# A change to a kernel

A Trainium2 kernel in raw Bass. Each change is traced through the code before it is run; then its result is given, and at the end why.

## The inputs

From the reference program:

~~~python
D_MODEL = 1024
BATCH = 1
SEQ = 512
DEPTH = 1
CHUNK = 64
GMLP_BLOCK = 128
GMLP_WIDTH = D_MODEL
GMLP_GROUPS = 8
GMLP_GROUP_DIM = GMLP_WIDTH // GMLP_GROUPS
MLSTM_HEADS = 4
MLSTM_HEAD_DIM = 256
MLSTM_WIDTH = MLSTM_HEADS * MLSTM_HEAD_DIM
CONV_K = 4
FFN_DIM = 4 * D_MODEL
EPS = 1e-6
OFF_U = 0
OFF_V = OFF_U + GMLP_WIDTH
OFF_Q = OFF_V + GMLP_WIDTH
OFF_K = OFF_Q + MLSTM_WIDTH
OFF_MV = OFF_K + MLSTM_WIDTH
OFF_O = OFF_MV + MLSTM_WIDTH
OFF_I = OFF_O + MLSTM_WIDTH
OFF_F = OFF_I + MLSTM_HEADS
OFF_GA = OFF_F + MLSTM_HEADS
OFF_GB = OFF_GA + D_MODEL
IN_COLS = OFF_GB + D_MODEL
_first_inputs = first_inputs
_narrow_inputs = first_inputs
DEPTH_2 = 2
HEAD_DIM = 64
A_HEADS = 4
DILATED_PATTERNS = ((128, 1), (512, 4), (2048, 16))
WIN_BLOCK = 64
B_HEADS = 8
MLA_Q_LORA = 384
MLA_KV_LORA = 256
MLA_NOPE = 64
MLA_ROPE = 32
MLA_V = 64
ROPE_THETA = 10000.0
C_HEADS = 4
DIFF_QK = 32
DIFF_V = 64
D_FF = 2816
QUERY_BLOCK = 128
NEG_INF = -1e30
def setup_inputs(seed=0):
    out = dict(first_inputs(seed))
    for name, value in second_inputs(seed + 1).items():
        if name != "x":
            out[name + "_2"] = value
    return out
def setup_inputs(seed=0):
    import zlib
    import numpy as np
    out = dict(_drawn_inputs(seed))
    spreads = {}
    factors = {'conv_b': 6.487,
     'ffn1_norm_2': 8.0,
     'mix_norm_2': 8.0,
     'mla_q_norm_2': 8.0,
     'mla_w_uq_2': 5.788,
     'mla_kv_norm_2': 8.0,
     'diff_lambda_q1_2': 8.0,
     'diff_lambda_k1_2': 8.0,
     'diff_lambda_q2_2': 8.0,
     'diff_lambda_k2_2': 8.0,
     'diff_head_norm_2': 41.789,
     'ffn2_norm_2': 8.0,
     'final_norm_2': 8.061}
    for name, (base, spread) in spreads.items():
        noise = np.random.default_rng([zlib.crc32(name.encode()), seed]).standard_normal(out[name].shape)
        drawn = base * np.exp(spread * noise) if base else spread * noise
        out[name] = __import__('jax').numpy.asarray(drawn.astype(out[name].dtype))
    for name, factor in factors.items():
        out[name] = (out[name] * factor).astype(out[name].dtype)
    return out
~~~

## The kernel

This version passes the check below. Parts that the changes do not touch are left out, as marked.

~~~python
import math
from contextlib import ExitStack
import numpy as np
import concourse.bass as bass
from concourse import mybir
F32 = mybir.dt.float32
I32 = mybir.dt.int32
ACT = mybir.ActivationFunctionType
ALU = mybir.AluOpType
AX_X = mybir.AxisListType.X
P = 128
S = 512
ST = S // P
D = 1024
DT = D // P
# ... lines 16 to 21 left out
CONV_K = 4
# ... lines 23 to 25 left out
A_HEADS, B_HEADS, C_HEADS = 4, 8, 4
NOPE, ROPE = 64, 32
Q_TILES, KV_TILES = 3, 2
SCALE_A = 64.0**-0.5
SCALE_B = (NOPE + ROPE) ** -0.5
# ... lines 31 to 34 left out
WINDOW_PATTERNS = ((128, 1), (512, 4), (2048, 16))
# ... lines 36 to 38 left out
UNIT = P
def each(name, n, first=0):
# ... lines 41 to 55 left out
SHAPES = {"u": (8, 16, 8, 8), "ga": (8, 16, 8, 8), "qk": (8, 16, 16, 8), "o": (8, 16, 8, 8),
# ... lines 57 to 120 left out
Q_IN, KV_IN, PE_IN, QC_IN, KC_IN, QA_IN, KA_IN = 0, 3, 5, 6, 8, 10, 12
def build(nc: bass.Bass, A: dict, out: bass.AP):
    with ExitStack() as ctx:
# ... lines 124 to 126 left out
        def sem(name):
            if name not in names:
                names[name] = ctx.enter_context(nc.semaphore(name))
            return names[name]
        h = sb("h", [P, DT, S])
        xn = sb("xn", [P, DT, S])
# ... lines 133 to 140 left out
        ps = ctx.enter_context(nc.psum_tensor("ps", [P, 8, S], F32))
        ident, swap, ones = consts[:, IDENT, :], consts[:, SWAP, :], consts[:, ONES, :]
        def part(at, tiles, width=S):
# ... lines 144 to 168 left out
        ssq = sb("ssq", [P, S])
# ... lines 170 to 179 left out
        proj = part(0, 14)
        v_ac = part(7168, ST)
        v_b = part(9216, ST)
        q_b = part(11264, B_HEADS)
        k_b = part(15360, B_HEADS)
        probs = part(19456, 6)
        qr = xn[:, 2:4, :]
        def bias_a(n):
            at = (4, 6, 0)[n % 3]
            return xn[:, at:at + 2, :]
        head_tmp = xn[:, 4:6, :]
        spread_inv = proj[:, 4:6, :]
# ... lines 192 to 194 left out
        tmp2 = part(22528, 4)
# ... lines 196 to 204 left out
        def chunk(name, c, it, per_it, layer):
            at = CHUNK_AT[name, it * per_it + c]
            return at % RING, at // RING + layer * (LAYER_CHUNKS // RING)
        def bank(name, t, it, per_it, layer):
            at = TILE0[name] + t
            return at % BANKS, at // BANKS + it * (per_it // BANKS) + layer * (LAYER_TILES // BANKS)
# ... lines 211 to 213 left out
        def wait_chunk(pe, name, c, it=0, per_it=0, layer=0):
            slot, before = chunk(name, c, it, per_it, layer)
            pe.wait_ge(sem(f"landed{slot}"), 16 * before + 16)
        def wait_bank(pe, name, t, it=0, per_it=0, layer=0):
            b, before = bank(name, t, it, per_it, layer)
            wait(pe, f"evacuated{b}", before)
        def wait_evacuated(eng, name, t, it=0, per_it=0, layer=0):
            b, before = bank(name, t, it, per_it, layer)
            eng.wait_ge(sem(f"evacuated{b}"), before + 1)
        def evacuated_count(name, t, layer=0):
# ... lines 224 to 227 left out
        def bank_ap(name, t):
            return ps[:, (TILE0[name] + t) % BANKS, :]
# ... lines 230 to 233 left out
        def steps(eng, total, per_body, body, peel=0):
            full = total // per_body
            for it in range(full):
                body(it, range(per_body))
            if total % per_body:
                body(full, range(total % per_body))
        def wait_tile(eng, name, u, it=0, layer=0):
            K, upc, total, per = SHAPES[name]
            it, u = it + u // per, u % per
            unit = u * K + K - 1
            if (unit + 1) % upc == 0:
                slot, before = chunk(name, unit // upc, it, per * K // upc, layer)
                eng.wait_ge(sem(f"used{slot}"), before + 1)
            else:
# ... lines 248 to 254 stand in the diff
                for u in places:
                    for k in range(K):
                        unit = u * K + k
                        if unit % upc == 0:
                            wait_chunk(pe, name, unit // upc, it, per_chunks, layer)
                        if k == 0:
                            wait_bank(pe, name, u, it, per, layer)
                        if ready is not None and u == 0:
                            pe.wait_ge(*ready(k))
                        slot = chunk(name, unit // upc, it, per_chunks, layer)[0]
                        w = ring[:, slot, (unit % upc) * UNIT:(unit % upc + 1) * UNIT]
                        mm = nc.tensor.matmul(bank_ap(name, u), w, moving(k), start=(k == 0), stop=(k == K - 1))
                        if (unit + 1) % upc == 0:
# ... lines 268 to 273 stand in the diff
                wait_chunk(pe, name, 2 * half + c, layer=layer)
            for st in range(ST):
                wait_bank(pe, name, tile_base + st, layer=layer)
                for k in range(DT):
                    slot = chunk(name, 2 * half + k // 4, 0, 0, layer)[0]
                    w = ring[:, slot, (k % 4) * S:(k % 4 + 1) * S]
                    mm = nc.tensor.matmul(bank_ap(name, tile_base + st), xn[:, k, st * P:(st + 1) * P], w,
# ... lines 281 to 283 left out
                    elif k == DT - 1:
                        mm.then_inc(sem(f"{name}_tile"), 1)
        def wait_token_tile(eng, name, half, st, layer=0, halves=2):
# ... lines 287 to 294 left out
        def norm_at(j, layer):
            return (j, SQUARES[j]) if j < 3 else (j + 5 * layer, 24 + SQ_LAYER[j - 3] + SQ_PER_LAYER * layer)
        N_LAST = 3 + 5 * LAYERS
        def sq_parity(j, t):
            return ((SQUARES[j] if j < 3 else 24 + SQ_LAYER[j - 3] if j < 8 else 0) + t) % 2
        def act_square(act, q, slot_buf, src):
            wait(act, "sq_added", q - 1)
            nc.scalar.activation(slot_buf, src, ACT.Square).then_inc(sem("sq_made"), 1)
        def dve_add_square(dve, q, slot_buf):
            dve.wait_ge(sem("sq_made"), q + 1)
# ... lines 305 to 315 stand in the diff
            dve.wait_ge(sem("nrm_sum"), n + 1)
            nc.vector.tensor_scalar(nrm[:, 0, :], ps[:, 7, 0:ST], 1.0 / width, EPS, ALU.mult, ALU.add)
            dve.drain()
            nc.vector.reciprocal(nrm[:, 1, :], nrm[:, 0, :]).then_inc(sem("nrm_recip"), 1)
            dve.wait_ge(sem("nrm_root"), n + 1)
            for st in range(ST):
                last = nc.vector.tensor_scalar(ssq[:, st * P:(st + 1) * P], ident, nrm[:, 2, st:st + 1], None,
                                               ALU.mult)
            last.then_inc(sem("nrm_diag"), 1)
            dve.wait_ge(sem("nrm_scale"), n + 1)
            nc.vector.memset(ssq[:, :], 0.0)
            dve.drain()
        def act_norm(act, n):
            act.wait_ge(sem("nrm_recip"), n + 1)
            nc.scalar.activation(nrm[:, 2, :], nrm[:, 1, :], ACT.Sqrt).then_inc(sem("nrm_root"), 1)
        def scaled(dve, dst, src, gain, name):
            nc.vector.scalar_tensor_tensor(dst, src, gain, ps[:, 6, :], ALU.mult, ALU.mult)\
                .then_inc(sem(name), 1)
        block = ctx.enter_context(nc.Block())
        @block.sync
        def _(sp):
            def load_one(name, src, units, total, layer):
                for c in range(total):
                    slot, before = chunk(name, c, 0, 0, layer)
                    wait(sp, f"used{slot}", before)
                    nc.sync.dma_start(ring[:, slot, 0:units * UNIT], src[layer * total + c, :, :])\
# ... lines 342 to 354 left out
            for layer in range(LAYERS):
# ... lines 356 to 358 left out
                load_one("in_v", A["w_in_v"], 16, 2, layer)
                load_one("uq", A["w_uq"], 9, 2, layer)
# ... lines 361 to 368 left out
        def _(pool):
# ... lines 370 to 387 left out
            def window(layer, n):
                if n > 2:
                    pool.wait_ge(sem("minima"), UNITS_2 * layer + 2 * (n - 3) + 2)
                nc.gpsimd.dma_start(bias_a(n), A["log_c"][n, :, :, :]).then_inc(sem(f"windows{n % 3}"), 16)
# ... lines 392 to 396 left out
            for layer in range(LAYERS):
                pool.wait_ge(sem("xn_m"), DT * layer + 1)
                for tiles in (q_b, k_b):
                    nc.gpsimd.memset(tiles[96:128, 0:B_HEADS:2, :], 0.0).then_inc(sem("zeros"), 1)
                    nc.gpsimd.memset(tiles[0:32, 1:B_HEADS:2, :], 0.0).then_inc(sem("zeros"), 1)
                pool.wait_ge(sem("roped"), 3 * layer + 1)
                for hd in range(B_HEADS):
                    at = 32 if hd % 2 else 64
                    nc.gpsimd.dma_start(k_b[at:at + 32, hd, :], proj[at:at + 32, PE_IN, :]).then_inc(sem("k_placed"), 16)
                wait_evacuated(pool, "in_v", ST - 1, layer=layer)
                for n in range(3):
                    window(layer, n)
                pool.wait_ge(sem("zeros"), 4 * layer + 4)
                for n in range(3):
                    bias(layer, n)
                for t in range(2):
                    pool.wait_ge(sem("roped"), 3 * layer + 2 + t)
                    for hd in range(4 * t, 4 * t + 4):
# ... lines 415 to 422 stand in the diff
            pe.wait_ge(sem("in_consts"), 16)
            pe_norm(pe, 0, 8)
            def ada_columns(g, tiles, bank):
                pe.wait_ge(sem("ada_summed"), g + 1)
# ... lines 427 to 433 left out
            for k in range(DT):
# ... lines 435 to 437 left out
                mm = nc.tensor.matmul(ps[0:36, 5, :], wif[:, k, :], xn[:, k, :], start=(k == 0), stop=(k == DT - 1))
# ... lines 439 to 441 left out
            pe_product(pe, "u", lambda k: xn[:, k, :])
# ... lines 443 to 447 left out
            for g in range(GROUPS):
                wait_bank(pe, "mix", g)
                pe.wait_ge(sem("v_normed"), ST)
                for nb in range(ST):
                    mm = nc.tensor.matmul(bank_ap("mix", g)[:, nb * P:(nb + 1) * P], v_tok[:, nb, g * P:(g + 1) * P],
                                          ws_t[:, g, :], start=True, stop=True)
                mm.then_inc(sem("mix_tile"), 1)
            pe_product(pe, "ga", lambda k: xn[:, k, :])
# ... lines 456 to 466 left out
            pe_product(pe, "qk", lambda k: xn[:, k, :])
# ... lines 468 to 470 left out
            pe_product(pe, "o", lambda k: xn[:, k, :])
            pe_product(pe, "gb", lambda k: xn[:, k, :])
# ... lines 473 to 475 left out
            def cell_scores(hd):
                for j in range(ST):
                    t = ST * hd + j
                    wait_bank(pe, "cell", t)
                    for v in range(VT):
                        mm = nc.tensor.matmul(bank_ap("cell", t)[:, 0:S - j * P],
# ... lines 482 to 514 left out
            pe_product(pe, "out1", lambda k: merged[:, k, :])
            pe_norm(pe, 1, 16)
            pe.wait_ge(sem("xn2"), DT)
            pe_product(pe, "ff1", lambda k: xn[:, k, :])
            pe.wait_ge(sem("ff1_squared3"), FF_TILES // 4)
            pe_product(pe, "ff2", lambda k: hid1[:, k, :])
            pe_norm(pe, 2, 24)
            def seven(name, pair, chunks, chunk0, layer, operand, first, number, chunk_number):
                bank0 = 4 * (number % 2)
                homes = {"a": (3, 0), "e": (0, 0), "b": (0, 1), "g": (1, 0), "d": (1, 1), "c": (2, 0), "f": (2, 1)}
                order = "aefcdbg" if first else "aebdgcf"
                opened = set()
                wait(pe, "pair_taken", number - 1)
                for n, quads in enumerate(chunks):
                    c = chunk0 + n
                    slot = chunk(name, c, 0, 0, layer)[0]
                    width, last_chunk = len(quads) * UNIT, n == len(chunks) - 1
                    wait_chunk(pe, name, c, layer=layer)
                    for product in order:
# ... lines 534 to 537 left out
                        for i, quad in enumerate(quads):
                            place = {"a": 0, "e": 1, "g": 3}.get(product)
                            if place is not None:
                                w = ring[:, slot, place * width + i * UNIT:place * width + (i + 1) * UNIT]
                            else:
                                j = {"d": 0, "b": 1, "c": 2, "f": 3}[product]
                                w = sums[:, (chunk_number + n) % 2, j * width + i * UNIT:j * width + (i + 1) * UNIT]
                            if first:
# ... lines 546 to 551 left out
                        elif product == order[-1]:
# ... lines 553 to 562 left out
            def up_operand(product, q):
                return {"a": xn[:, q, 0:HALF], "e": xn[:, q + 4, 0:HALF], "f": xn[:, q + 4, HALF:S],
                        "d": xn[:, q, HALF:S], "c": xn_t[:, 0, q, :], "b": xn_t[:, 1, q, :],
# ... lines 566 to 570 left out
            def ffn(name, down, normed, n, last_sq, layer):
                pe_norm(pe, n, last_sq)
# ... lines 573 to 575 left out
                for p in range(DOWN_PAIRS):
                    seven(down, p, DOWN_QUADS, 3 * p, layer, down_operand, p == 0, at * FFN_PAIRS + F_TILES + p,
                          at * FFN_CHUNKS + F_TILES + 3 * p)
            for layer in range(LAYERS):
                n, q = norm_at(3, layer)
# ... lines 581 to 598 stand in the diff
                for t in range(4):
                    wait_bank(pe, "uk", t, layer=layer)
                    for k in range(KV_TILES):
                        w = ring[:, slot, (t * KV_TILES + k) * UNIT:(t * KV_TILES + k + 1) * UNIT]
                        mm = nc.tensor.matmul(bank_ap("uk", t), w, proj[:, KV_IN + k, :], start=(k == 0),
                                              stop=(k == KV_TILES - 1))
                    mm.then_inc(sem("uk_tile"), 1)
                for t in range(ST):
                    wait_bank(pe, "uv", t, layer=layer)
                    for k in range(KV_TILES):
                        w = ring[:, slot, (8 + 4 * k) * UNIT:(12 + 4 * k) * UNIT]
# ... lines 610 to 620 stand in the diff
                        for t in range(ST):
                            wait_evacuated(pe, "uv", t, layer=layer)
                    if n > 1:
                        name = "exps" if step(n - 2)[0] == "B" else "minima"
# ... lines 625 to 630 left out
                    for u in range(2):
                        if kind == "A":
                            r = slice(64 * u, 64 * u + 64)
                            q, k = proj[r, QA_IN + g, qs], proj[r, KA_IN + g, :]
                        elif kind == "C":
                            r = slice(64 * (g % 2) + 32 * u, 64 * (g % 2) + 32 * u + 32)
                            q, k = proj[r, QC_IN + g // 2, qs], proj[r, KC_IN + g // 2, :]
                        else:
                            q, k = q_b[:, 2 * g + u, qs], k_b[:, 2 * g + u, :]
# ... lines 640 to 654 left out
                def weigh(j):
# ... lines 656 to 659 left out
                    for kt in range(ST):
                        for u in range(2):
                            if kind == "A":
                                v = v_ac[:, kt, 64 * (2 * g + u):64 * (2 * g + u) + 64]
                            elif kind == "C":
# ... lines 665 to 683 left out
                for n in range(ATT_STEPS + 6):
# ... lines 685 to 688 left out
                    if pair_ending(n - 3) is not None:
                        weigh(pair_ending(n - 3))
                    if head_pair(n - 6) is not None:
# ... lines 692 to 700 left out
        def _(act):
# ... lines 702 to 731 left out
            nc.scalar.activation(rows[:, 5, :], rows[:, 5, :], ACT.Exp, scale=-1.0).then_inc(sem("rows_ready"), 1)
# ... lines 733 to 737 left out
            for n in range(2 * HEADS):
                act.wait_ge(sem("spread"), n + 1)
                dst = (neg_m, e_mt)[n % 2]
                nc.scalar.activation(dst[:, n // 2, :], ps[:, 4 + n % 2, :], ACT.Copy).then_inc(sem("spread_read"), 1)
# ... lines 742 to 745 left out
            for half in range(2):
                for st in range(ST):
                    t = ST * half + st
                    wait_token_tile(act, "mv", half, st)
                    nc.scalar.activation(mv[:, st, half * S:(half + 1) * S], bank_ap("mv", t), ACT.Copy)\
                        .then_inc(evacuated("mv", t), 1)
            for t in range(8):
                wait_tile(act, "o", t)
                nc.scalar.activation(so[:, t, :], bank_ap("o", t), ACT.Sigmoid).then_inc(evacuated("o", t), 1)
            for t in range(8):
                wait_tile(act, "gb", t)
                wait(act, "gb_used", t - 3)
                nc.scalar.activation(tmp[:, t % 4, :], bank_ap("gb", t), ACT.Sigmoid)\
# ... lines 759 to 774 left out
            for t in range(DT):
                wait_evacuated(act, "out1", t)
                act_square(act, SQUARES[1] + t, tmp[:, t % 2, :], h[:, t, :])
            act_norm(act, 1)
            for k in range(DT):
                act.wait_ge(sem("scaled2"), k + 1)
                nc.scalar.activation(xn[:, k, :], xn[:, k, :], ACT.Identity, bias=mod[:, 24 + k:25 + k])\
                    .then_inc(sem("xn2"), 1)
            def ff1(it, places):
                for u in places:
                    wait_tile(act, "ff1", u, it)
                    wait(act, f"ff1_squared{u % 4}", it * 2 + u // 4)
                    nc.scalar.activation(tmp[:, u % 4, :], bank_ap("ff1", u), ACT.Relu)\
                        .then_inc(evacuated("ff1", u), 1)
                    if it == 0 and u in (4, 6):
# ... lines 790 to 794 left out
            def ff2(it, places):
                for u in places:
                    wait_evacuated(act, "ff2", u, it, 4)
                    act_square(act, SQUARES[2] + it * 4 + u, tmp[:, u % 2, :], h[:, it * 4 + u, :])
            steps(nc.scalar, 8, 4, ff2)
            act_norm(act, 2)
            for t in range(DT):
                act.wait_ge(sem("block1"), t + 1)
                act_square(act, 24 + t, tmp2[:, t % 2, :], h[:, t, :])
            def take_first(number):
                act.wait_ge(sem("pair_a"), number + 1)
                wait(act, "pair_taken", number)
                nc.scalar.activation(gate_w[:, 2, :], ps[:, 4 * (number % 2) + 3, 0:HALF], ACT.Copy)\
                    .then_inc(sem("first_taken"), 1)
            def ffn(name, down, base_q, layer):
# ... lines 810 to 815 left out
                for p in range(DOWN_PAIRS):
                    take_first(at * FFN_PAIRS + F_TILES + p)
                    for u in (2 * p, 2 * p + 1):
                        act.wait_ge(sem("h_made"), DT * at + u + 1)
                        act_square(act, base_q + u, down_sq[:, u % 2, :], h[:, u, :])
            for layer in range(LAYERS):
# ... lines 822 to 848 stand in the diff
                    nc.scalar.activation(k_b[0:64, 2 * t, :], bank_ap("uk", t)[0:64], ACT.Copy)
                    nc.scalar.activation(k_b[64:128, 2 * t + 1, :], bank_ap("uk", t)[64:128], ACT.Copy)\
                        .then_inc(evacuated("uk", t), 1)
                for t in range(ST):
                    if t < ST - 1:
# ... lines 854 to 857 left out
                    nc.scalar.activation(v_b[:, t, :], bank_ap("uv", t), ACT.Copy).then_inc(evacuated("uv", t), 1)
                def exps(n):
                    kind, g, i = step(n)
                    j = pair_of(n)
                    for u in range(2):
# ... lines 863 to 869 left out
                        nc.scalar.activation(dst, ps[:, 2 * (n % 2) + u, :] if kind == "B" else dst, ACT.Exp,
                                             bias=minima[:, unit % 8:unit % 8 + 1], scale=1.0 if kind == "B" else -1.0,
                                             accum_out=total).then_inc(sem("exps"), 1)
                def turned(n):
# ... lines 874 to 878 left out
                    nc.scalar.activation(dst, ps[:, 4, :].rearrange("p (t s) -> p t s", t=ST), ACT.Copy)\
                        .then_inc(sem("copied4"), 1)
                def spread(j):
                    act.wait_ge(sem("turned4"), TURNS[0] * layer + TURN["norm", j] + 1)
                    wait(act, "mixed", 8 * layer + j - 1)
                    nc.scalar.activation(spread_inv[:, j % 2, :], ps[:, 4, :], ACT.Copy).then_inc(sem("copied4"), 1)
# ... lines 885 to 890 left out
                for n in range(ATT_STEPS + 7):
# ... lines 892 to 895 left out
                    if pair_ending(n - 3) is not None:
                        spread(pair_ending(n - 3))
                    if head_pair(n - 5) is not None:
                        head_square(head_pair(n - 5))
                    if head_pair(n - 7) is not None:
                        head_root(head_pair(n - 7))
                n, q = norm_at(7, layer)
                for t in range(DT):
                    wait_evacuated(act, "out2", t, layer=layer)
                    act_square(act, q + t, tmp2[:, sq_parity(7, t), :], h[:, t, :])
                act_norm(act, n)
                ffn("up_b", "down_b", norm_at(3, layer + 1)[1], layer)
            act_norm(act, N_LAST)
        @block.vector
        def _(dve):
            nc.vector.memset(ssq[:, :], 0.0)
            def ada_chunk(g, k):
# ... lines 913 to 916 left out
                if k == 0:
                    last = nc.vector.tensor_scalar(ada_sum[g], w, cact[:, 0:1], None, ALU.mult)
                else:
                    last = nc.vector.scalar_tensor_tensor(ada_sum[g], w, cact[:, k:k + 1], ada_sum[g], ALU.mult, ALU.add)
                last.then_inc(sem(f"used{slot}"), 1)
# ... lines 922 to 924 left out
            def ada_take(count, bank, at, n):
                dve.wait_ge(sem("ada_columns"), count)
                first = at % 16
# ... lines 928 to 1023 left out
            for t in range(16):
# ... lines 1025 to 1031 left out
                for back in range(1, CONV_K):
                    dve.drain()
                    last = nc.vector.scalar_tensor_tensor(acc[:, back:S], src[:, 0:S - back], tap(CONV_K - 1 - back),
                                                          acc[:, back:S], ALU.mult, ALU.add)
                last.then_inc(evacuated("qk", t % 8), 1)
# ... lines 1037 to 1153 left out
            def ff1(it, places):
                for u in places:
                    wait_evacuated(dve, "ff1", u, it, 8)
# ... lines 1157 to 1169 left out
            def ff2(it, places):
                for u in places:
                    wait_tile(dve, "ff2", u, it)
# ... lines 1173 to 1183 left out
            def col(name, n=0):
                return lcols[:, COL2[name] + n:COL2[name] + n + 1]
            def weight_sums(name, c, quads, layer, chunk_number):
                slot, before = chunk(name, c, 0, 0, layer)
                width = len(quads) * UNIT
# ... lines 1189 to 1223 left out
            def operand_sums(b11, b12, b21, b22, t3, t2, t4, ready):
                nc.vector.tensor_tensor(t3, b22, b12, ALU.subtract).then_inc(*ready[0])
                dve.drain()
                nc.vector.tensor_tensor(b12, b12, b11, ALU.subtract).then_inc(*ready[1])
                dve.drain()
                nc.vector.tensor_tensor(t2, b22, b12, ALU.subtract).then_inc(*ready[2])
                dve.drain()
                nc.vector.tensor_tensor(t4, b21, t2, ALU.subtract).then_inc(*ready[3])
                dve.drain()
            def ffn(name, down, normed, gain, n, base_q, layer):
                at = 2 * layer + (name == "up_b")
                chunk0 = at * FFN_CHUNKS
                def next_sums(c):
                    if c < F_TILES:
                        weight_sums(name, c, UP_QUADS[0], layer, chunk0 + c)
                    elif c < FFN_CHUNKS:
                        weight_sums(down, c - F_TILES, DOWN_QUADS[(c - F_TILES) % 3], layer, chunk0 + c)
                next_sums(0)
                dve_norm(dve, n, D)
                for k in range(DT):
                    scaled(dve, xn[:, k, :], h[:, k, :], col(gain, k), normed)
                dve.drain()
                operand_sums(xn[:, 0:4, 0:HALF], xn[:, 0:4, HALF:S], xn[:, 4:8, 0:HALF], xn[:, 4:8, HALF:S],
# ... lines 1247 to 1267 left out
                for p in range(DOWN_PAIRS):
# ... lines 1269 to 1276 left out
                    for u in (2 * p, 2 * p + 1):
                        dve_add_square(dve, base_q + u, down_sq[:, u % 2, :])
            for layer in range(LAYERS):
                dve.drain()
                nc.vector.tensor_copy(lcols[:, :], cols[:, bass.ds(N_COLS_1 + layer * N_COLS_2, N_COLS_2)])
                dve.drain()
                ffn("up_a", "down_a", "xn_a", "ffn_a", norm_at(3, layer)[0], norm_at(4, layer)[1], layer)
# ... lines 1284 to 1290 stand in the diff
                        at = COL1[by[0]] + by[1]
                        last = nc.vector.tensor_scalar(proj[:, t, :], bank_ap("in", t), cols[:, at:at + 1], None, ALU.mult)
                    else:
                        last = nc.vector.tensor_copy(proj[:, t, :], bank_ap("in", t))
                    last.then_inc(evacuated("in", t), 1)
                def rope(dst, count):
                    dve.wait_ge(sem("swapped"), count)
                    nc.vector.tensor_tensor(tmp2[:, 2, :], ps[:, 5, :], sin_t, ALU.mult)
# ... lines 1299 to 1314 stand in the diff
                    kind, g, i = step(n)
                    dve.wait_ge(sem("scores"), ATT_STEPS * layer + n + 1)
                    for u in range(2):
                        unit = 2 * n + u
                        src, out_min = ps[:, 2 * (n % 2) + u, :], minima[:, unit % 8:unit % 8 + 1]
                        if kind == "A":
                            dve.wait_ge(sem("biases"), 2 * ST * layer + n + 1)
                            last = nc.vector.tensor_tensor_reduce(probs[:, unit % 6, :], src, bias_a(n)[:, u, :],
                                                                  SLOPES[2 * (2 * g + u)], 3.0e38, ALU.add, ALU.min, out_min)
                        elif kind == "C":
                            last = nc.vector.tensor_tensor_reduce(probs[:, unit % 6, :], src, dist[:, i, :],
                                                                  SLOPES[2 * g + 1], 3.0e38, ALU.add, ALU.min, out_min)
                        else:
                            last = nc.vector.tensor_reduce(out_min, src, AX_X, ALU.max, negate=True)
                        last.then_inc(sem("minima"), 1)
                def join(n):
# ... lines 1331 to 1336 left out
                    nc.vector.scalar_tensor_tensor(by, one, col("neg_lam"), inv, ALU.mult, ALU.mult)
                    dve.drain()
                    first, second = probs[:, 2 * n % 6, :], probs[:, (2 * n + 1) % 6, :]
                    nc.vector.scalar_tensor_tensor(first, second, by, first, ALU.mult, ALU.add).then_inc(sem("joined"), 1)
# ... lines 1341 to 1361 left out
                def head_norm(c):
                    dve.wait_ge(sem("head_root"), 2 * layer + c + 1)
                    nc.vector.scalar_tensor_tensor(mixed[:, 6 + c, :], mixed[:, 6 + c, :], col("head"),
                                                   head_tmp[:, 1, :], ALU.mult, ALU.mult).then_inc(sem("heads_normed"), 1)
                for n in range(ATT_STEPS + 8):
# ... lines 1367 to 1370 left out
                    if pair_ending(n - 1) is not None:
# ... lines 1372 to 1374 left out
                    if pair_ending(n - 4) is not None:
                        mix(pair_ending(n - 4))
                    if head_pair(n - 6) is not None:
                        head_inverse(head_pair(n - 6))
                    if head_pair(n - 8) is not None:
                        head_norm(head_pair(n - 8))
                dve.drain()
                n, q = norm_at(7, layer)
                for t in range(DT):
                    wait_tile(dve, "out2", t, 0, layer)
                    nc.vector.tensor_tensor(h[:, t, :], h[:, t, :], bank_ap("out2", t), ALU.add)\
                        .then_inc(evacuated("out2", t), 1)
                    dve_add_square(dve, q + t, tmp2[:, sq_parity(7, t), :])
                ffn("up_b", "down_b", "xn_b", "ffn_b", n, norm_at(3, layer + 1)[1], layer)
            dve_norm(dve, N_LAST, D)
            for t in range(DT):
                scaled(dve, h[:, t, :], h[:, t, :], cols[:, COL1["final2"] + t:COL1["final2"] + t + 1], "result")
def columns(v):
    return np.ascontiguousarray(v.reshape(-1, P).T)
def units(w, order, upc):
    K = w.shape[0] // P
    w = w[:, order].reshape(K, P, -1, P).transpose(2, 0, 1, 3).reshape(-1, upc, P, P)
    return np.ascontiguousarray(w.transpose(0, 2, 1, 3).reshape(-1, P, upc * P))
def quads(w, pairs, groups):
    K = w.shape[0] // P
# ... lines 1400 to 1405 left out
def wide(w):
    K = w.shape[0] // P
    return np.ascontiguousarray(w.reshape(K // 4, 4, P, S).transpose(0, 2, 1, 3).reshape(-1, P, 4 * S))
def lay_out(x):
# ... lines 1410 to 1415 left out
    A["w_v"] = np.concatenate([wide(w_in[:, D + n * S:D + (n + 1) * S]) for n in range(2)])
    A["w_u"] = units(w_in, every, 16)
    A["w_qk"] = units(w_in, 2 * D + np.arange(2 * D), 16)
    A["w_mv"] = np.concatenate([wide(w_in[:, 4 * D + n * S:4 * D + (n + 1) * S]) for n in range(2)])
    A["w_o"] = units(w_in, 5 * D + every, 16)
    A["w_ga"] = units(w_in, 6 * D + 8 + every, 16)
    A["w_gb"] = units(w_in, 7 * D + 8 + every, 16)
# ... lines 1423 to 1427 left out
    A["w_out1"] = units(f["w_out"][0], every, 16)
    A["w_ff1"] = units(f["w_ff1"][0], np.arange(4 * D), 16)
    A["w_ff2"] = units(f["w_ff2"][0], every, 16)
    A["ws_t"] = np.ascontiguousarray(f["gmlp_ws"][0].transpose(2, 0, 1))
    A["bs_row"] = np.ascontiguousarray(np.broadcast_to(f["gmlp_bs"][0][None], (P, GROUPS, P)))
    for n, tag in ((1, "a"), (2, "b")):
        ups, downs = [], []
        for layer in range(LAYERS):
            gate = f[f"ffn{n}_w_gate_2"][layer].reshape(D, F_TILES, 1, P)
            up = f[f"ffn{n}_w_up_2"][layer].reshape(D, F_TILES, 1, P)
            both = np.concatenate([gate, up], axis=2).reshape(D, -1)
            ups.append(quads(both, [(2 * t, 2 * t + 1) for t in F_ORDER], UP_QUADS))
            downs.append(quads(f[f"ffn{n}_w_down_2"][layer], [(2 * p, 2 * p + 1) for p in range(DOWN_PAIRS)],
                               DOWN_QUADS))
        A[f"w_up_{tag}"], A[f"w_down_{tag}"] = np.concatenate(ups), np.concatenate(downs)
    a0, b0, c0 = 0, 768, 1440
    kpe = np.tile(b0 + 640 + np.arange(ROPE), 4)
    order = np.concatenate([b0 + np.arange(384), b0 + 384 + np.arange(256), kpe, c0 + np.arange(512),
                            a0 + np.arange(512)])
    nope = (np.arange(B_HEADS)[:, None] * (NOPE + ROPE) + np.arange(NOPE)).ravel()
    roped = (np.arange(B_HEADS)[:, None] * (NOPE + ROPE) + NOPE + np.arange(ROPE)).ravel()
    k_cols = (np.arange(B_HEADS)[:, None] * 128 + np.arange(64)).ravel()
    w_in2, w_in_v, w_uq, w_ukv = [], [], [], []
    for layer in range(LAYERS):
# ... lines 1452 to 1458 stand in the diff
        w_ukv.append(np.concatenate([keys, vals], axis=2))
    A["w_in2"], A["w_in_v"] = np.concatenate(w_in2), np.concatenate(w_in_v)
    A["w_uq"], A["w_ukv"] = np.concatenate(w_uq), np.concatenate(w_ukv)
    A["w_out2"] = np.concatenate([units(f["w_out_2"][layer].reshape(DT, P, D)[OUT_ROWS].reshape(D, D), every, 16)
# ... lines 1463 to 1471 left out
    for scale, odd in ((SCALE_A, 0), (SCALE_C, 1)):
        parts += [np.repeat([[-scale / SLOPES[2 * (2 * t + u) + odd]] for u in range(2)], 64, axis=0) for t in range(2)]
    for layer in range(LAYERS):
# ... lines 1475 to 1477 left out
    A["cols"] = np.ascontiguousarray(np.concatenate(parts, axis=1).astype(np.float32))
# ... lines 1479 to 1481 left out
    A["pos"] = np.ascontiguousarray(np.concatenate([np.broadcast_to(pos[None], (P, S)), pos.reshape(ST, P).T], axis=1))
# ... lines 1483 to 1491 left out
    count = sum(((off % d == 0) & (off // d <= w // 2 // d)).astype(int) for w, d in WINDOW_PATTERNS)
    logs = np.where(count > 0, -np.log(np.maximum(count, 1)), 1e30).reshape(1, ST, P, 1, S)
# ... lines 1494 to 1508 left out
~~~

## The check

Each version is built for the chip and then run in the instruction-level simulator with its race detector on. The run must end, and the outputs must be finite and agree with the reference within bounds. A version can fail by a data race, a semaphore race, a deadlock, NaN or inf, wrong values, a read of memory that it has not written, or a refusal by the build. The simulator fills memory that was never written with NaN and refuses most reads of bytes that still belong to an earlier tile.

## Change 1, to the kernel above

~~~diff
--- before.py
+++ after.py
@@ -248,7 +248,7 @@
                 mids = [x for x in range(per) if (x * K + K) % upc]
                 all_mids = sum(1 for x in range(total) if (x * K + K) % upc)
                 eng.wait_ge(sem(f"{name}_tile"), mids.index(u) + 1 + it * len(mids) + layer * all_mids)
-        def pe_product(pe, name, moving, layer=0, ready=None):
+        def pe_product(pe, name, moving, layer=0, ready=None, between=None):
             K, upc, total, per = SHAPES[name]
             per_chunks = per * K // upc
             def body(it, places):
@@ -268,6 +268,8 @@
                             mm.then_inc(sem(f"used{slot}"), 1)
                         elif k == K - 1:
                             mm.then_inc(sem(f"{name}_tile"), 1)
+                    if between is not None:
+                        between(it * per + u)
             steps(nc.tensor, total, per, body)
         def pe_token_product(pe, name, half, tile_base, layer=0):
             for c in range(2):
@@ -305,11 +307,15 @@
             nc.vector.tensor_tensor(ssq[:, :], ssq[:, :], slot_buf, ALU.add).then_inc(sem("sq_added"), 1)
             dve.drain()
         def pe_norm(pe, n, last_square):
+            pe_norm_sums(pe, last_square)
+            pe_norm_scale(pe, n)
+        def pe_norm_sums(pe, last_square):
             pe.wait_ge(sem("sq_added"), last_square)
             for st in range(ST):
                 mm = nc.tensor.matmul(ps[:, 7, st:st + 1], ssq[:, st * P:(st + 1) * P], ones[:, 0:1],
                                       start=True, stop=True)
             mm.then_inc(sem("nrm_sum"), 1)
+        def pe_norm_scale(pe, n):
             pe.wait_ge(sem("nrm_diag"), n + 1)
             nc.tensor.matmul(ps[:, 6, :], ones, ssq[:, :], start=True, stop=True).then_inc(sem("nrm_scale"), 1)
         def dve_norm(dve, n, width):
@@ -415,8 +421,10 @@
                         at = 32 if hd % 2 else 64
                         r = 32 * (hd % 4)
                         nc.gpsimd.dma_start(q_b[at:at + 32, hd, :], qr[r:r + 32, t, :]).then_inc(sem("q_placed"), 16)
+                window(layer, 3)
                 for n in range(3, 2 * ST):
-                    window(layer, n)
+                    if n + 1 < 2 * ST:
+                        window(layer, n + 1)
                     bias(layer, n)
         @block.tensor
         def _(pe):
@@ -581,18 +589,33 @@
                 ffn("up_a", "down_a", "xn_a", n, q + 8, layer)
                 n, q = norm_at(4, layer)
                 pe_norm(pe, n, q + 8)
-                pe_product(pe, "in", lambda k: xn[:, k, :], layer, lambda k: (sem("xn_m"), DT * layer + k + 1))
+                def low_rank_norms(u):
+                    n, q = norm_at(5, layer)
+                    if u == 4:
+                        pe_norm_sums(pe, q + Q_TILES)
+                    elif u == 5:
+                        pe_norm_scale(pe, n)
+                    elif u == 7:
+                        pe_norm_sums(pe, q + Q_TILES + KV_TILES)
+                    elif u == 8:
+                        pe.wait_ge(sem("q_normed"), Q_TILES * layer + Q_TILES)
+                        pe_norm_scale(pe, n + 1)
+                    elif u == 9:
+                        wait_evacuated(pe, "in", PE_IN, layer=layer)
+                        nc.tensor.matmul(ps[:, 5, :], swap, proj[:, PE_IN, :], start=True, stop=True)\
+                            .then_inc(sem("swapped"), 1)
+                def turn_queries(u):
+                    if u in (3, 5):
+                        t = u // 2 - 1
+                        wait_evacuated(pe, "uq", t, layer=layer)
+                        pe.wait_ge(sem("roped"), 3 * layer + t + 1)
+                        nc.tensor.matmul(ps[:, 5, :], swap, qr[:, t, :], start=True, stop=True)\
+                            .then_inc(sem("swapped"), 1)
+                pe_product(pe, "in", lambda k: xn[:, k, :], layer, lambda k: (sem("xn_m"), DT * layer + k + 1),
+                           low_rank_norms)
                 pe_token_product(pe, "in_v", 0, 0, layer)
-                wait_evacuated(pe, "in", 13, layer=layer)
-                wait_evacuated(pe, "in", 12, layer=layer)
-                nc.tensor.matmul(ps[:, 5, :], swap, proj[:, PE_IN, :], start=True, stop=True)\
-                    .then_inc(sem("swapped"), 1)
-                for j, count in ((5, 3), (6, 2)):
-                    n, q = norm_at(j, layer)
-                    if j == 6:
-                        pe.wait_ge(sem("q_normed"), Q_TILES * layer + Q_TILES)
-                    pe_norm(pe, n, q + count)
-                pe_product(pe, "uq", lambda k: proj[:, Q_IN + k, :], layer)
+                wait_evacuated(pe, "in_v", ST - 1, layer=layer)
+                pe_product(pe, "uq", lambda k: proj[:, Q_IN + k, :], layer, None, turn_queries)
                 pe.wait_ge(sem("kv_normed"), KV_TILES * layer + KV_TILES)
                 wait_chunk(pe, "ukv", 0, layer=layer)
                 slot = chunk("ukv", 0, 0, 0, layer)[0]
@@ -610,11 +633,6 @@
                         mm = nc.tensor.matmul(bank_ap("uv", t), proj[:, KV_IN + k, t * P:(t + 1) * P], w,
                                               start=(k == 0), stop=(k == KV_TILES - 1))
                     mm.then_inc(sem("uv_tile" if t < ST - 1 else f"used{slot}"), 1)
-                wait_evacuated(pe, "uq", 5, layer=layer)
-                for t in range(2):
-                    pe.wait_ge(sem("roped"), 3 * layer + t + 1)
-                    nc.tensor.matmul(ps[:, 5, :], swap, qr[:, t, :], start=True, stop=True)\
-                        .then_inc(sem("swapped"), 1)
                 def scores(n):
                     kind, g, i = step(n)
                     if n == 0:
@@ -822,27 +840,36 @@
                 act_norm(act, norm_at(3, layer)[0])
                 ffn("up_a", "down_a", norm_at(4, layer)[1], layer)
                 act_norm(act, norm_at(4, layer)[0])
-                for t in (1, 3, 5, 8, 9, 12, 13):
+                def take_in(t):
                     wait_tile(act, "in", t, 0, layer)
                     nc.scalar.activation(proj[:, t, :], bank_ap("in", t), ACT.Copy).then_inc(evacuated("in", t), 1)
+                def square_in(t):
+                    wait_evacuated(act, "in", t, layer=layer)
+                    act_square(act, norm_at(5, layer)[1] + t, tmp2[:, t % 2, :], proj[:, t, :])
+                take_in(1)
+                for t in range(Q_TILES):
+                    square_in(t)
+                take_in(3)
+                act_norm(act, norm_at(5, layer)[0])
+                for t in range(Q_TILES, Q_TILES + KV_TILES):
+                    square_in(t)
+                take_in(5)
+                act_norm(act, norm_at(6, layer)[0])
+                for t in (8, 9, 12, 13):
+                    take_in(t)
                 for t in range(ST):
                     wait_token_tile(act, "in_v", 0, t, layer, 1)
                     nc.scalar.activation(v_ac[:, t, :], bank_ap("in_v", t), ACT.Copy)\
                         .then_inc(evacuated("in_v", t), 1)
-                wait_evacuated(act, "in", 12, layer=layer)
-                for j, first, count in ((5, Q_IN, Q_TILES), (6, KV_IN, KV_TILES)):
-                    n, q = norm_at(j, layer)
-                    for t in range(count):
-                        act_square(act, q + t, tmp2[:, sq_parity(j, t), :], proj[:, first + t, :])
-                    act_norm(act, n)
                 for t in range(6):
                     wait_tile(act, "uq", t, 0, layer)
-                    if t < 4:
-                        nc.scalar.activation(q_b[0:64, 2 * t, :], bank_ap("uq", t)[0:64], ACT.Copy, scale=SCALE_B)
-                        last = nc.scalar.activation(q_b[64:128, 2 * t + 1, :], bank_ap("uq", t)[64:128], ACT.Copy,
+                    if t > 1:
+                        hd = 2 * t - 4
+                        nc.scalar.activation(q_b[0:64, hd, :], bank_ap("uq", t)[0:64], ACT.Copy, scale=SCALE_B)
+                        last = nc.scalar.activation(q_b[64:128, hd + 1, :], bank_ap("uq", t)[64:128], ACT.Copy,
                                                     scale=SCALE_B)
                     else:
-                        last = nc.scalar.activation(qr[:, t - 4, :], bank_ap("uq", t), ACT.Copy, scale=SCALE_B)
+                        last = nc.scalar.activation(qr[:, t, :], bank_ap("uq", t), ACT.Copy, scale=SCALE_B)
                     last.then_inc(evacuated("uq", t), 1)
                 for t in range(4):
                     act.wait_ge(sem("uk_tile"), 4 * layer + t + 1)
@@ -1284,7 +1311,7 @@
                 dve_norm(dve, norm_at(4, layer)[0], D)
                 for k in range(DT):
                     scaled(dve, xn[:, k, :], h[:, k, :], col("mix", k), "xn_m")
-                for t in (0, 2, 4, 6, 7, 10, 11):
+                def take_in(t):
                     wait_tile(dve, "in", t, 0, layer)
                     by = {QC_IN: ("q_c", 0), QC_IN + 1: ("q_c", 1), QA_IN: ("q_a", 0), QA_IN + 1: ("q_a", 1)}.get(t)
                     if by is not None:
@@ -1299,16 +1326,28 @@
                     nc.vector.tensor_tensor(dst, dst, cos_t, ALU.mult)
                     dve.drain()
                     nc.vector.tensor_tensor(dst, dst, tmp2[:, 2, :], ALU.add).then_inc(sem("roped"), 1)
+                    dve.drain()
+                def add_in(t):
+                    dve_add_square(dve, norm_at(5, layer)[1] + t, tmp2[:, t % 2, :])
+                take_in(0)
+                add_in(0)
+                add_in(1)
+                take_in(2)
+                add_in(2)
+                take_in(4)
+                dve_norm(dve, norm_at(5, layer)[0], Q_TILES * P)
+                for t in range(Q_TILES):
+                    scaled(dve, proj[:, Q_IN + t, :], proj[:, Q_IN + t, :], col("qn", t), "q_normed")
+                for t in range(Q_TILES, Q_TILES + KV_TILES):
+                    add_in(t)
+                take_in(6)
+                take_in(7)
+                dve_norm(dve, norm_at(6, layer)[0], KV_TILES * P)
+                for t in range(KV_TILES):
+                    scaled(dve, proj[:, KV_IN + t, :], proj[:, KV_IN + t, :], col("kvn", t), "kv_normed")
                 rope(proj[:, PE_IN, :], 3 * layer + 1)
-                for j, first, count, gain, name, width in (
-                        (5, Q_IN, Q_TILES, "qn", "q_normed", Q_TILES * P),
-                        (6, KV_IN, KV_TILES, "kvn", "kv_normed", KV_TILES * P)):
-                    n, q = norm_at(j, layer)
-                    for t in range(count):
-                        dve_add_square(dve, q + t, tmp2[:, sq_parity(j, t), :])
-                    dve_norm(dve, n, width)
-                    for t in range(count):
-                        scaled(dve, proj[:, first + t, :], proj[:, first + t, :], col(gain, t), name)
+                take_in(10)
+                take_in(11)
                 for t in range(2):
                     rope(qr[:, t, :], 3 * layer + 2 + t)
                 def least(n):
@@ -1452,7 +1491,7 @@
         w = f["w_in_2"][layer]
         w_in2.append(units(w, order, 16))
         w_in_v.append(wide(np.concatenate([w[:, 512:768], w[:, 1952:2208]], axis=1)))
-        w_uq.append(units(f["mla_w_uq_2"][layer], np.concatenate([nope, roped]), 9))
+        w_uq.append(units(f["mla_w_uq_2"][layer], np.concatenate([roped, nope]), 9))
         ukv = f["mla_w_ukv_2"][layer]
         keys = units(ukv, k_cols, 8)
         vals = ukv[:, k_cols + 64].reshape(KV_TILES, P, S).transpose(1, 0, 2).reshape(1, P, 8 * P)
~~~

### Trace

1. Hunks in order.
- `pe_product` gains `between`, called after each tile with `it * per + u`.
- `pe_norm` is split into `pe_norm_sums` (bank 7, `nrm_sum`) and `pe_norm_scale` (bank 6, `nrm_scale`).
- Pool: `window(layer, 3)` is hoisted and each `window(n + 1)` precedes `bias(n)` (xn 4:6, 6:8, 0:2, `windows{n%3}`).
- PE: the two low-rank norms and the first swap move inside "in"; the qr swaps move inside "uq"; the waits on in 12, in 13 and uq 5 go.
- ACT: order of in tiles and squares, tmp2 slot `t % 2`, uq tiles 0 and 1 to qr.
- DVE: same reordering, with a `drain` after `rope`.
- Host: `[roped, nope]` for `w_uq`.

2. Does `between` break an accumulation? It stands after the k loop, past `stop=(k == K - 1)`, so the tile is finished. If "in" is cut into bodies, `it * per + u` still gives 0..13. Banks 5, 6 and 7 hold swap and norm results; the `BANKS` constant is left out, but `wait(act, "gb_used", t - 3)`, `tmp[:, t % 4, :]` and a `per` of 4 in ff2 fit four rotating banks, 0 to 3. That count is used below.

3. Deadlock in "in", first trips. PE makes tiles 0 to 3. DVE: `take_in(0)`, then `add_in(0)` waits for ACT's square 0. ACT: `take_in(1)`, then square 0 waits for DVE's evacuation of tile 0, already done. Square 1 waits for ACT's own tile 1. DVE adds both, then `take_in(2)`; square 2 waits for that; `add_in(2)` follows. PE at u=4 needs tile 0 evacuated: done. `between(4)` waits `sq_added` at q+3, which needs nothing past tile 2. DVE then does `take_in(4)`, produced before the sums, and enters `dve_norm`. No cycle here.

4. Middle trips. PE u=5 needs tile 1 evacuated: done. `between(5)` waits `nrm_diag`; DVE's diagonal waits `nrm_root`; ACT reaches `act_norm` after `take_in(3)`, whose tile exists. PE sends `nrm_scale`, DVE clears ssq, drains, and scales q. u=6 needs tile 2, u=7 needs tile 3: both taken. `between(7)` waits q+5: squares 3 and 4 need in 3 (ACT) and in 4 (DVE), both taken. DVE then takes 6 and 7, both made before the sums. ACT takes 5 and roots. `between(8)` waits `q_normed` 3·layer+3, then `nrm_diag` for n+1, which is norm 6 since `norm_at` returns `j + 5 * layer`. All are reachable.

5. Last trips. u=9 waits ACT's evacuation of tile 5, then swaps into bank 5 and raises `swapped`. u=10 and 11 need tiles 6 and 7, taken by DVE before its second norm. u=12 and 13 need 8 and 9, taken by ACT after its second root. DVE's `rope(PE_IN)` receives `swapped`, then takes 10 and 11. in_v's first two tiles wait for these. The chain ends.

6. Can banks 6 and 7 be overwritten while read? Norm 5's scale into bank 6 follows the `xn_m` waits, all eight through `ready(k)` at u=0, so the mix-norm reads are done. Norm 6's scale follows `q_normed`, so the q reads are done. Bank 7 is rewritten at u=7 after PE met `nrm_diag` at u=5, which DVE sends after reading bank 7.

7. Does `t % 2` break the square slots? Square t waits `sq_added` at q-1, so every square but the newest has been added. Slots run 0,1,0,1,0 across both norms: square 3 in slot 1 follows the addition of square 1. The preceding squares of the ffn were all added before norm 4 ended. DVE uses the same `t % 2`. tmp2 tile 2 in `rope` is separate, and the new `dve.drain()` orders its reuse.

8. Is ssq stable? `add_in(3)` comes after `dve_norm`'s `memset` and `drain`, and the memset follows `nrm_scale`; PE's sums precede that. In-place `scaled` on proj 0..2 follows the counts that include ACT's squares, so ACT's reads are over. PE's uq reads proj 0..2 after the `q_normed` wait at u=8; uk keeps its `kv_normed` wait.

9. qr is xn 2:4. Could ACT write it while in_v reads xn? PE now waits in_v ST-1 evacuated before uq, and ACT writes qr only after a uq tile. Windows touch xn 0:2 and 4:8 only. At u=3, t=0: PE waits uq 0 evacuated and `roped` 3·layer+1, so bank 5 has been read by the PE_IN rope. At u=5, t=1: `roped` 3·layer+2, given by DVE after `swapped` 3·layer+2. Neither blocks ACT, which keeps evacuating uq. No cycle.

10. Removed waits. uq 5 evacuated: scores still wait every uv at n=0, and ACT evacuates uv after all of uq and uk, each completing through evacuated counts that free later banks. in 12 and 13: ACT takes them before in_v. QA tiles 10 and 11 are DVE's; in_v's first two tiles wait on those banks. Later waits for `q_placed` in scores are in left-out lines, untouched by the diff.

11. Pool windows. `window(n+1)` overwrites the buffer of step n-2 and waits `minima` 2(n-2)+2, exactly that step. For n=3: window 4 waits 4, steps 0 and 1. Step 3 needs bias 3, issued after that wait; steps 0 and 1 need only biases 0 and 1, so no circle. Last: n=6 brings window 7, waiting 10; n=7 brings none. `windows{n%3}` keeps its order per index. The inside of `bias` is left out, but three distinct buffers are live at n-1, n, n+1.

12. Values. roped is 256 columns, tiles 0 and 1, heads 4t..4t+3, matching `r = 32 * (hd % 4)`. nope gives tiles 2..5, `hd = 2 * t - 4` = 0,2,4,6. Tile sets {1,3,5,8,9,12,13} and {0,2,4,6,7,10,11} still cover 14 with the same scaling. q_b rows from ACT (0:64 even, 64:128 odd) and from DMA (64:96, 32:64) are disjoint.

13. Same-engine gaps on DVE: `take_in(4)` to kv `scaled` has many drains between; `take_in(2)` to q `scaled` has too. The PE_IN rope reads ACT's tile through PE's wait and `swapped`. The Trainium skill's VectorE page warns that its own pipeline flush does not make a same-engine read safe, so the explicit drains matter, and they are present.

14. Weighing: no fault was met on the printed lines. The riskiest access is ACT's early write of qr over xn 2:4, closed by ACT's own waits for the in_v and uq tiles; next is bank 6 reuse, closed by the `q_normed` wait. What remains is doubt over left-out lines. The forecast is a pass.

Verdict before the run: it passes the check (chance of passing: 86 in 100).

### Result

The version passed the check. It also gave the right result on a Trainium2 chip.

## Why change 1 passed

A near version failed with a data race:

~~~text
RaceCondition: Single-core race (core 0)
READ(ssq) without proper synchronization with prior op WRITE(ssq) which is DVE instruction #803, but this READ is only synchronized with DVE instructions through #802.
Prior Instruction I-12317 : DVE TensorScalarPtr wait:S[nrm_root]>=7 out=[dt.float32@ssq_set:[[512, 128], [1, 128]]] in=[dt.float32@consts_sb_set:[[640, 128], [1, 128]], dt.float32@nrm_set+8:[[12, 128], [1, 1]]] op0=AluOpType.mult reverse0=False op1=AluOpType.bypass reverse1=False apply_transpose=False is_tensor_scalar_addr=False is_scalar_tensor_tensor=False is_tensor_tensor_scan=False negate_second_output=False 
[cut]
~~~

From that version to this one:

~~~diff
--- before.py
+++ after.py
@@ -270,5 +270,5 @@
                             mm.then_inc(sem(f"{name}_tile"), 1)
                     if between is not None:
-                        between(u)
+                        between(it * per + u)
             steps(nc.tensor, total, per, body)
         def pe_token_product(pe, name, half, tile_base, layer=0):
~~~

The fragile place is the index handed to `between`. `low_rank_norms` counts tiles of the whole product (4, 5, 7, 8, 9), but `steps` restarts `places` at 0 in every body. "in" has 14 tiles; its `per` is left out, 8 being likely. `between(it * per + u)` turns local 0 to 5 of the second body into 8 to 13, so each norm action runs once, in the order DVE expects.

The near version passed plain `u`. With a `per` of 8, branches 8 and 9 were then never met, and 4 and 5 came again at tiles 12 and 13. At tile 12, `pe_norm_sums(pe, q + Q_TILES)` waits for a `sq_added` value long since reached, then reads ssq. At tile 13, `pe_norm_scale(pe, n)` likewise finds `nrm_diag` n+1 already met.

The message's writer waits `S[nrm_root]>=7`, so n is 6: the kv norm's diagonal of layer 0, written from `ident` into the first 128 columns of ssq. The reader is not named; likely it is the repeated sums after tile 12, ordered through #802, likely the reciprocal, by way of ACT's evacuation. In this version the sums for norm 6 precede its diagonal, and the scale waits `nrm_diag` 7.

The rule comes from the code and the message: a monotonic semaphore's earlier value orders nothing written later.

The trace in hindsight. The forecast was right. Step 2 decided it, with "`it * per + u` still gives 0..13"; steps 4, 6 and 8 then close norm 6 with `q_normed`, `nrm_diag` and the `memset`. The counts recomputed hold: `sq_added` q+3 and q+5, `minima` 4 and 10, swap points u=3 and u=5. Step 2's four banks, and the bank claims in steps 3, 4, 5 and 10, rest on left-out `BANKS` and `TILE0`; step 11 leaves the inside of `bias` open. The pass and the correct chip result settle those doubts for this version only. The trace named as riskiest the qr write and bank 6, and did not ask what a repeated index would do to ssq.

To carry over. When a per-tile callback with waits is hung on a loop cut into bodies, check that the index it gets is the whole product's, since a repeated local index repeats its actions behind waits already met.
